# A change to a kernel

A Trainium2 kernel in Tile. Each change is traced through the code before it is run; then its result is given, and at the end why.

## The inputs

From the reference program:

~~~python
D_MODEL = 1024
BATCH = 1
SEQ = 256
DEPTH = 2
D_MIX = D_MODEL
HEAD_DIM = 64
A_HEADS = 4
A_WIDTH = A_HEADS * HEAD_DIM
A_CHUNK = 128
B_HEADS = 8
B_DK = 64
B_DV = 64
B_WIDTH = B_HEADS * B_DV
B_CONV = 4
B_CHUNK = 64
C_HEADS = 4
C_DK = 32
C_DV = 64
C_KEY = C_HEADS * C_DK
C_WIDTH = C_HEADS * C_DV
C_RANK = 16
C_TAU = 16.0
C_CHUNK = 64
D_FF = 2816
ALPHA = (2.0 * DEPTH) ** 0.25
BETA_INIT = (8.0 * DEPTH) ** -0.25
EPS = 1e-5
SPLITS = (A_WIDTH, A_WIDTH,
          3 * B_WIDTH, B_WIDTH, B_HEADS, B_HEADS,
          C_KEY, C_KEY, C_WIDTH, C_WIDTH, C_RANK)
D_IN = sum(SPLITS)
DEPTH_2 = 1
MIX_WIDTH = D_MODEL
A_WIDTH_2 = MIX_WIDTH // 2
B_WIDTH_2 = MIX_WIDTH - A_WIDTH_2
A_HEADS_2 = A_WIDTH_2 // HEAD_DIM
B_HEADS_2 = B_WIDTH_2 // (2 * HEAD_DIM)
DIL_PATTERNS = ((128, 1), (512, 4), (2048, 16))
BAND_BLOCK = 128
Q_BLOCK = 128
N_EXPERTS = 32
TOP_K = 4
D_FF_2 = D_MODEL
SWIGLU_LIMIT = 7.0
SWIGLU_ALPHA = 1.702
MOE_BLOCK = 128
RMS_EPS = 1e-6
def setup_inputs(seed=0):
    out = dict(first_inputs(seed))
    for name, value in second_inputs(seed + 1).items():
        if name != "x":
            out[name + "_2"] = value
    return out
def setup_inputs(seed=0):
    import zlib
    import numpy as np
    out = dict(_drawn_inputs(seed))
    spreads = {}
    factors = {'sgu_ln_g': 5.6,
     'sgu_ln_b': 8.0,
     'gla_gate_up': 2.705,
     'gla_gate_b': 5.015,
     'gla_norm_g': 2.787,
     'norm1_g_2': 3.433,
     'a_q_norm_g_2': 8.0,
     'a_k_norm_g_2': 8.0,
     'b_q_norm_g_2': 6.852,
     'b_k_norm_g_2': 6.672,
     'lambda_q1_2': 62.232,
     'lambda_k1_2': 200.0,
     'lambda_q2_2': 3.185,
     'diff_norm_g_2': 4.298,
     'b_router_2': 17.279,
     'b_gate_up_2': 38.856,
     'b_down_2': 48.944,
     'norm2_g_2': 2.814}
    for name, (base, spread) in spreads.items():
        noise = np.random.default_rng([zlib.crc32(name.encode()), seed]).standard_normal(out[name].shape)
        drawn = base * np.exp(spread * noise) if base else spread * noise
        out[name] = jnp.asarray(drawn.astype(out[name].dtype))
    for name, factor in factors.items():
        out[name] = (out[name] * factor).astype(out[name].dtype)
    return out
~~~

## The kernel

This version passes the check below. Parts that the changes do not touch are left out, as marked.

~~~python
import itertools
import math
from contextlib import ExitStack
import concourse.bass as bass
import concourse.tile as tile
from concourse import mybir
from concourse._compat import with_exitstack
F32 = mybir.dt.float32
F32R = mybir.dt.float32r
AF = mybir.ActivationFunctionType
OP = mybir.AluOpType
AX = mybir.AxisListType
PSUM = bass.MemoryType.PSUM
P = 128
D = 1024
KD = D // P
T = 256
# ... lines 18 to 26 left out
class Kernel:
    def __init__(self, ctx, tc, a, out):
# ... lines 29 to 32 left out
        self.raw = pool("raw").tile([P, 4, 2048], F32, name="raw")
# ... lines 34 to 36 left out
        self.xp = ctx.enter_context(tc.tile_pool(name="xp", bufs=1, side="right"))
# ... lines 38 to 41 left out
        self.uid, self.turn = 0, itertools.count()
        self.beside = lambda: None
        self.consts()
    def n(self, s):
        self.uid += 1
        return f"{s}_{self.uid}"
# ... lines 48 to 51 left out
    def consts(self):
        nc, c = self.nc, self.const
        with self.tc.tile_pool(name="cscratch", bufs=1) as tmp:
            self.make_consts(tmp)
        self.xn = [self.keep.tile([P, D], F32, name=f"xn{t}") for t in range(2)]
        self.xT = self.xp.tile([P, KD, 2 * T], F32R, tag="xT", name="xT")
# ... lines 58 to 66 left out
    def mix_consts(self, tmp, io):
# ... lines 68 to 76 left out
        self.same = c.tile([P, P], F32, name="same")
        nc.vector.tensor_scalar(self.same, f64, p64, None, op0=OP.is_equal)
        self.incl = c.tile([P, P], F32, name="incl")
        nc.vector.scalar_tensor_tensor(self.incl, io, 0.0, self.same, op0=OP.is_ge, op1=OP.mult)
        self.after = c.tile([P, P], F32, name="after")
        nc.vector.scalar_tensor_tensor(self.after, io, 0.0, self.same, op0=OP.is_lt, op1=OP.mult)
# ... lines 83 to 112 left out
        self.hd = c.tile([P, 4], F32, name="hd")
# ... lines 114 to 156 left out
    def rows(self, pool, src, width, name, queue=None):
# ... lines 158 to 160 left out
    def rstd(self, pool, var, eps, scale=1.0):
        nc = self.nc
        w = var.shape[1]
        e = pool.tile([P, w], F32, tag="rs_e", name=self.n("rs_e"))
        nc.vector.tensor_scalar(e, var, scale, eps, op0=OP.mult, op1=OP.add)
        r = pool.tile([P, w], F32, tag="rs_r", name=self.n("rs_r"))
        nc.gpsimd.tensor_tensor(r, e, self.mhalf[:, :w], op=OP.pow)
        return r
    def rstd_wide(self, pool, var, eps, scale):
        nc = self.nc
        w = var.shape[1]
        e, r, q = (pool.tile([P, w], F32, tag=f"rw{i}", name=self.n("rw"), bufs=2) for i in range(3))
        nc.vector.tensor_scalar(e, var, scale, eps, op0=OP.mult, op1=OP.add)
        nc.scalar.activation(r, e, AF.Ln)
        nc.scalar.activation(r, r, AF.Exp, scale=-0.5)
        nc.vector.tensor_tensor(q, r, r, op=OP.mult)
        nc.vector.scalar_tensor_tensor(q, q, -0.5, e, op0=OP.mult, op1=OP.mult)
        nc.vector.scalar_tensor_tensor(r, q, 1.5, r, op0=OP.add, op1=OP.mult)
        return r
    def to_T(self, src, t, ks=range(KD), psum=None, halves=None):
        nc = self.nc
        ks = list(ks)
        for at in range(0, len(ks), 4):
            kk = ks[at : at + 4]
            assert kk == list(range(kk[0], kk[0] + len(kk)))
            b = psum[:, at // 4] if psum is not None else self.bank()
# ... lines 187 to 191 left out
            l = xT[:, :, T + t * P : T + (t + 1) * P]
            nc.scalar.activation(h, v, AF.Copy)
            nc.vector.tensor_tensor(l, v, h.bitcast(F32), op=OP.subtract)
    def residual(self, acc, t, scale):
        for q in range(2):
            x = self.xn[t][:, q * 512 : (q + 1) * 512]
            self.nc.vector.scalar_tensor_tensor(acc[q], x, scale, acc[q], op0=OP.mult, op1=OP.add)
    def add_norm(self, pool, t, acc, eps, g, b, y):
# ... lines 200 to 205 left out
        r = self.rstd(pool, mv[:, 1:2], eps)
        hs = [slice(h * 512, (h + 1) * 512) for h in range(2)]
# ... lines 208 to 211 left out
    def up_pieces(self, w1, w3, c, small=False):
# ... lines 213 to 215 left out
        raw = [self.piece(s) for s in src]
        return [[r[:, :, j * P : (j + 1) * P] for r in raw] for j in range(2)]
# ... lines 218 to 220 left out
    def ffn(self, w1, w3, w2, ln_g, ln_b, defer=2, extra=2, ahead=None, then=None, hook={}, after=None):
# ... lines 222 to 225 left out
        with self.tc.tile_pool(name=self.n("ffn"), bufs=2, reuse_waits="tile") as pool:
            acc = [[self.bank() for _ in range(2)] for _ in range(2)]
            def up(c):
                halves, hl = ahead if c == 0 else (self.up_pieces(w1, w3, c), None)
                gT = pool.tile([P, 2, 2 * T], F32R, tag="gT", name=self.n("gT"), bufs=3)
                for j in range(2):
# ... lines 232 to 240 left out
                    tmp = pool.tile([P, 2, T], F32, tag="tmp", name=self.n("tmp"))
                    nc.scalar.activation(tmp, w[:, :, T:], AF.Copy)
                    ab = pool.tile([P, 2, T], F32, tag="ab", name=self.n("ab"))
                    nc.vector.tensor_tensor(ab, w[:, :, :T], tmp, op=OP.add)
                    s = pool.tile([P, T], F32, tag="sl", name=self.n("sl"))
                    nc.scalar.activation(s, ab[:, 0], AF.Silu)
                    gf = pool.tile([P, T], F32, tag="gf", name=self.n("gf"))
                    nc.vector.tensor_tensor(gf, s, ab[:, 1], op=OP.mult)
                    nc.scalar.activation(gT[:, j, :T], gf, AF.Copy)
                    nc.vector.tensor_tensor(gT[:, j, T:], gf, gT[:, j, :T].bitcast(F32), op=OP.subtract)
                return gT
            def products(gT, j, t, q, h, l, first, stop):
                gh = gT[:, j, t * P : (t + 1) * P]
                gl = gT[:, j, T + t * P : T + (t + 1) * P]
# ... lines 255 to 258 left out
            def down(c, gT):
# ... lines 260 to 262 left out
                for j in range(2):
                    h, l = self.split(r[:, j : j + 1], pools=pools if c >= NCH - extra else None)
                    if late:
                        kept.append((gT, j, h, l))
# ... lines 267 to 273 left out
            kept, prev = [], None
            for c in range(NCH):
                gT = up(c)
                if c == 2:
                    g_row = self.rows(pool, ln_g, D, "ln_g", nc.sync)
                    b_row = self.rows(pool, ln_b, D, "ln_b", nc.sync)
# ... lines 280 to 287 left out
            early = len(kept) - 2 * extra
            for gT, j, h, l in kept[:early]:
                for q in range(2):
                    products(gT, j, 1, q, h, l, False, False)
            for q in range(2):
                for i, (gT, j, h, l) in enumerate(kept[early:]):
# ... lines 294 to 302 left out
    def natural_parts(self, srcs, n, q, low=None):
        r = self.raw_half()
        v = r[:, : 4 * n].rearrange("p (k f) -> p k f", k=4)
        at = 0
        for s in srcs:
            s = s[q * 512 : (q + 1) * 512, :].rearrange("(k p) f -> p k f", p=P)
            self.nc.sync.dma_start(v[:, :, at : at + s.shape[2]], s)
            at += s.shape[2]
        for kk in (0, 2):
            yield self.split(v[:, kk : kk + 2], low)
    def natural(self, srcs, n, parts=None):
        w, hl = self.wide(), list(parts[1]) if parts else []
        def products(ks, t):
            for k in ks:
                xh = self.xT[:, k, t * P : (t + 1) * P]
                xl = self.xT[:, k, T + t * P : T + (t + 1) * P]
# ... lines 319 to 333 left out
    def mixing_loads(self, l, pool):
# ... lines 335 to 345 left out
        for name, w in (("gdn_a_log", 8), ("gdn_dt_bias", 8), ("gla_gate_b", 128), ("gla_norm_g", 64), ("gdn_norm_g", 64),
                        ("sgu_ln_g", 256), ("sgu_ln_b", 256)):
            self.par[name] = self.rows(pool, a[name][l], w, name)
# ... lines 349 to 360 left out
    def mixing(self, l, ahead, after):
        nc, a, tc = self.nc, self.a, self.tc
        cols = lambda c0, c1: a["w_in"][l][:, c0:c1]
        with tc.tile_pool(name=self.n("mix"), bufs=1, reuse_waits="tile") as mp, tc.tile_pool(name=self.n("md"), bufs=1, space=bass.MemoryType.DRAM) as dp:
# ... lines 365 to 371 left out
            nc.scalar.activation(nega, self.par["gdn_a_log"], AF.Exp)
# ... lines 373 to 415 left out
            def products(ks, t, qs):
                for k in ks:
                    xh, xl = (self.xT[:, k, at + t * P : at + (t + 1) * P] for at in (0, T))
# ... lines 419 to 446 left out
    def out_gemm(self, acc, w, xT, ks, first, last, scale=None, gain=None):
        nc = self.nc
        for k0 in ks:
# ... lines 450 to 452 left out
            for j in range(2):
# ... lines 454 to 456 left out
                closed = start and scale is not None
                for t in range(2):
                    xh = xT(k)[:, t * P : (t + 1) * P]
                    xl = xT(k)[:, T + t * P : T + (t + 1) * P]
# ... lines 461 to 465 left out
                    if closed:
                        self.residual([acc[t][:, 0], acc[t][:, 1]], t, scale)
# ... lines 468 to 472 left out
    def gate_out(self, o, gate, heads, dst):
        nc = self.nc
        hv = lambda x: x.rearrange("p (h i) -> p h i", h=heads)
        sq = self.b2("osq")[:, : heads * 64]
        nc.scalar.activation(sq, o, AF.Square)
        ss = self.mp.tile([P, heads], F32, tag="oss", name=self.n("oss"), bufs=2)
        nc.vector.tensor_reduce(ss, hv(sq), AX.X, OP.add)
        nc.vector.tensor_tensor(sq, o, gate, op=OP.mult)
        r = self.rstd(self.mp, ss, 1e-5, scale=1.0 / 64)
        nc.vector.tensor_tensor(hv(dst), hv(sq), r[:, :, None].to_broadcast([P, heads, 64]), op=OP.mult)
    def sgu(self, cols):
# ... lines 484 to 487 left out
        for t in range(2):
# ... lines 489 to 495 left out
            r = self.rstd(self.mp, mv[:, 1:2], 1e-5)
            nc.vector.scalar_tensor_tensor(v, v, mv[:, 0:1], g_row, op0=OP.subtract, op1=OP.mult)
            nc.vector.scalar_tensor_tensor(v, v, r, b_row, op0=OP.mult, op1=OP.add)
            uvs.append(uv)
# ... lines 500 to 519 left out
    def gla(self, n1, vr):
# ... lines 521 to 541 left out
        nc.scalar.activation(e, e, AF.Exp, scale=-1.0)
        nc.scalar.activation(e, e, AF.Ln, bias=1.0)
# ... lines 544 to 551 left out
        nc.scalar.activation(ex, b, AF.Exp)
        qk = self.b2("gqd")
        qd, ki = qk[:, 0:256], qk[:, 256:512]
        nc.scalar.activation(ki, b[:, 0:256], AF.Exp, scale=-1.0)
# ... lines 556 to 560 left out
        hd = self.hd
        pT = self.b2("gpT")
        b = self.bank()
        for t in range(2):
            qe = self.b2("gqe").rearrange("p (c h i) -> p c h i", c=2, h=4)
            for c in range(2):
                n = 2 * t + c
                nc.gpsimd.tensor_tensor(qe[:, c], qd[:, None, n * 64 : n * 64 + 64].to_broadcast([P, 4, 64]),
                                        hd[:, :, None].to_broadcast([P, 4, 64]), op=OP.mult)
# ... lines 570 to 575 left out
        for n in range(3):
            t, c = n // 2, n % 2
            r = slice(c * 64, c * 64 + 64)
# ... lines 579 to 581 left out
            nc.vector.tensor_tensor(S[n + 1].rearrange("p (h i) -> p h i", h=4), b[:, :256].rearrange("p (h i) -> p h i", h=4),
                                    hd[:, :, None].to_broadcast([P, 4, 64]), op=OP.mult)
# ... lines 584 to 586 left out
        for t in range(2):
            b = self.bank()
            for c in range(2):
                n = 2 * t + c
                r = slice(c * 64, c * 64 + 64)
# ... lines 592 to 600 left out
    def conv(self, cols, b0, eng=None):
# ... lines 602 to 605 left out
        for half in range(2):
# ... lines 607 to 609 left out
            for j in range(2):
                self.conv_block(w[:, 0, j * T : (j + 1) * T], *self.split(r[:, :, j * P : (j + 1) * P]))
# ... lines 612 to 615 left out
            for j in range(2):
                eng.tensor_scalar(cv[:, j], pre[:, j], cw(3, blk + j), None, op0=OP.mult)
                for i in range(3):
                    eng.scalar_tensor_tensor(cv[:, j, 3 - i :], pre[:, j, : T - 3 + i], cw(i, blk + j), cv[:, j, 3 - i :], op0=OP.mult, op1=OP.add)
            nc.scalar.activation(o[:, 2 * half : 2 * half + 2], cv, AF.Silu)
        return o
    def unit(self, x, bias):
        nc = self.nc
        sq = self.b4("sq").rearrange("p (b i) -> p b i", b=4)
        nc.scalar.activation(sq, x, AF.Square)
        rs = self.b4("rs").rearrange("p (b i) -> p b i", b=4)
        for q in range(2):
            b = self.bank()
            for j in range(2):
                nc.tensor.matmul(b[:, j * T : (j + 1) * T], self.same, sq[:, 2 * q + j], start=True, stop=True)
            nc.scalar.activation(rs[:, 2 * q : 2 * q + 2], b.rearrange("p (b i) -> p b i", b=2), AF.Ln, bias=self.e6)
        nc.scalar.activation(rs, rs, AF.Exp, scale=-0.5, bias=bias)
        out = []
        for t in range(2):
            out.append(self.held("KQ", "KQ", 4).rearrange("p (b i) -> p b i", b=4))
            ts = slice(t * P, (t + 1) * P)
# ... lines 637 to 649 left out
    def ada(self, r, pool):
# ... lines 651 to 658 left out
        def load(k):
            for hf in range(2):
# ... lines 661 to 663 left out
                pieces.append(v)
# ... lines 665 to 667 left out
        for k in range(KD):
            if k < KD - 1:
                load(k + 1)
            for hf in range(2):
                v, o = pieces.pop(0), acc[:, 2 * hf : 2 * hf + 2]
# ... lines 673 to 681 left out
        self.mod.append(m)
        yield
    def gain_rows(self, A, name, scratch):
        self.row_into(scratch, self.a[name], self.nc.sync)
        yield
        self.nc.vector.scalar_tensor_tensor(A, A, 1.0, scratch, op0=OP.add, op1=OP.mult)
# ... lines 688 to 693 left out
    def mod_row(self, r, ix):
        src = self.mods[ix // 2, 2 * (ix % 2) : 2 * (ix % 2) + 2].rearrange("a f -> (a f)")
        self.nc.gpsimd.dma_start(r, bass.AP(tensor=src.tensor, offset=src.offset, ap=[[0, P], [1, D]]))
        return r
    def second_consts(self, sp):
        nc = self.nc
        I32 = mybir.dt.int32
        self.biasA = sp.tile([P, 8, 384], F32, name="biasA")
        self.biasB = sp.tile([P, 4, 384], F32, name="biasB")
        di, mi = (self.biasB[:, i].bitcast(I32) for i in range(2))
# ... lines 704 to 716 left out
        for at, val in ((2.0, math.log(2.0)), (3.0, math.log(1.5))):
            nc.vector.tensor_scalar(mf, cnt, at, val, op0=OP.is_ge, op1=OP.mult)
            nc.vector.tensor_tensor(ln, ln, mf, op=OP.add)
        for h in range(8):
            nc.vector.scalar_tensor_tensor(self.biasA[:, h], d, -(2.0 ** -(h + 1)), ln, op0=OP.mult, op1=OP.add)
        for h in range(4):
            nc.vector.scalar_tensor_tensor(self.biasB[:, h], d, -(2.0 ** (-2 * (h + 1))), neg, op0=OP.mult, op1=OP.add)
    def mod_norm(self, t, src, A, B, h, sq, halves=None):
        nc = self.nc
        ss = self.sp.tile([P, 1], F32, tag="mn_s", name=self.n("mn_s"), bufs=2)
        nc.scalar.activation(sq, src, AF.Square, accum_out=ss)
        r = self.rstd(self.sp, ss, 1e-6, scale=1.0 / D)
        hs = [slice(q * 512, (q + 1) * 512) for q in range(2)]
# ... lines 730 to 734 left out
    def attention_loads(self, ap):
# ... lines 736 to 744 left out
        dg = self.rows(ap, a["diff_norm_g_2"][0], 128, "dg", nc.sync)
        self.att_par = gt, lq, dg
    def route_loads(self, pool):
# ... lines 748 to 750 left out
        self.route_par = self.rows(pool, a["b_router_2"][0], 32, "br"), wr
    def attention(self, after_norm, scratch, ob, ahead):
        nc, a = self.nc, self.a
        with self.tc.tile_pool(name="att", bufs=1, reuse_waits="tile") as ap:
            gt, lq, dg = self.att_par
            s01, s23, x2 = self.slot(), self.slot(), self.slot([P, KD, 2 * T], F32R)
            (s0, s1), (s2, s3) = ([x[:, i * 2048 : (i + 1) * 2048] for i in range(2)] for x in (s01, s23))
            xT2 = {0: x2[:, 0:4], 4: x2[:, 4:8]}
            xk = lambda k: xT2[k // 4 * 4][:, k % 4]
            quarter = lambda x, i, n=512: x[:, i * n : (i + 1) * n]
            qkT = {i: quarter(x, j, 1024).rearrange("p (a i) -> p a i", a=4) for i, x, j in ((3, s0, 0), (4, s0, 1), (0, s2, 0), (1, s2, 1))}
# ... lines 762 to 775 stand in the diff
            gcol = ap.tile([P, 4], F32, name="gcol")
            for i in range(4):
                nc.vector.tensor_scalar(gcol[:, i : i + 1], b[:, i : i + 1], 0.125 if i % 2 == 0 else 1.0, None, op0=OP.mult)
            lp = ap.tile([P, 2, 64], F32, name="lp")
            nc.vector.tensor_tensor(lp, lq[:, 0::2], lq[:, 1::2], op=OP.mult)
            ls = ap.tile([P, 2], F32, name="ls")
            nc.vector.tensor_reduce(ls, lp, AX.X, OP.add)
            nc.scalar.activation(ls, ls, AF.Exp)
            nlam = ap.tile([P, 1], F32, name="nlam")
            nc.vector.scalar_tensor_tensor(nlam, ls[:, 1:2], -0.2, ls[:, 0:1], op0=OP.add, op1=OP.subtract)
            nc.vector.tensor_scalar(dg, dg, 0.8, None, op0=OP.mult)
            def qk(i, w, col):
                out = qkT[i]
                sq = square(squares[i] if i in squares else scratch())
# ... lines 790 to 796 stand in the diff
                    for t in range(2):
                        b = self.bank()
                        for p in range(4):
                            nc.tensor.transpose(b[:, p * P : (p + 1) * P], sq[:, t, p * P : (p + 1) * P], self.ident)
                        nc.scalar.activation(out[:, :, t * P : (t + 1) * P], b.rearrange("p (a i) -> p a i", a=4), AF.Copy, scale=gcol[:, col : col + 1])
                return out, turn
            def values(i, v):
                w = self.natural([cols(i)], 512)
                for t in range(2):
# ... lines 806 to 842 stand in the diff
                    vh = lambda t: va[t][:, hd * 64 : hd * 64 + 64]
                    nc.tensor.matmul(o[r, 0:T], vh(0), eT[c][:, 0:T], start=True, stop=False)
                    nc.tensor.matmul(o[r, P:T], vh(1), eT[c][:, T:384], start=False, stop=True)
                hi, lo = xk(p)[:, 0:T], xk(p)[:, T:]
# ... lines 847 to 871 stand in the diff
                b = self.bank()
                for k in range(4):
                    nc.tensor.transpose(b[:, k * P : (k + 1) * P], ob[t][:, k * P : (k + 1) * P], self.ident)
                v = b.rearrange("p (k i) -> p k i", k=4)
                hi = xT2[4][:, :, t * P : (t + 1) * P]
                nc.scalar.activation(hi, v, AF.Copy)
                nc.vector.tensor_tensor(xT2[4][:, :, T + t * P : T + (t + 1) * P], v, hi.bitcast(F32), op=OP.subtract)
            def at(*steps):
                stages.append(lambda: [f(*x) for f, *x in steps])
            qb, turn = qk(3, w3, 2)
            at(), at((turn,))
            w4 = self.natural([cols(4)], 512)
            self.rows2 = after_norm()
            gain2 = self.gain_rows(self.rows2[0], "norm2_g_2", scratch())
            next(gain2)
# ... lines 887 to 910 stand in the diff
            for t in range(2):
                for q in range(2):
                    for k in (2, 3):
                        xh, xl = (xk(k)[:, o + t * P : o + (t + 1) * P] for o in (0, T))
# ... lines 915 to 920 stand in the diff
        self.i64 = c.tile([P, 64], F32, name="i64")
        nc.gpsimd.iota(self.i64, pattern=[[1, 64]], base=0, channel_multiplier=0, allow_small_or_imprecise_dtypes=True)
        self.before = c.tile([P, P], F32, name="before")
        nc.vector.tensor_tensor(self.before, self.causal, self.ident, op=OP.subtract)
        self.ones = c.tile([P, P], F32, name="ones")
        nc.vector.memset(self.ones, 1.0)
        self.eye32 = c.tile([P, 32], F32, name="eye32")
        nc.vector.tensor_reduce(self.eye32, self.ident.rearrange("p (j e) -> p e j", j=4), AX.X, OP.add)
    def route(self, mp, acc, rb):
        nc, a = self.nc, self.a
        E = 32
        br, wr = self.route_par
        x3 = self.raw2.tile([P, 4096], F32, tag="raw2", name=self.n("xT3"))[:, : KD * T].rearrange("p (t k i) -> p t k i", t=2, k=KD)
        self.prefetch(5)
        self.moe_tiles()
        idle = self.bank()
        def busy(n):
            for _ in range(n):
                nc.tensor.matmul(idle[:, :P], self.ident, self.ident, start=True, stop=True)
        h2 = [rb.tile([P, D], F32, tag=f"h{t}", name=self.n("h2")) for t in range(2)]
        src = [x.rearrange("p a b -> p (a b)") for x in acc]
        A, B = self.rows2
        hs = [slice(q * 512, (q + 1) * 512) for q in range(2)]
        hi, lo = self.h2
        r = []
        def begin(t):
            ss = self.sp.tile([P, 1], F32, tag="mn_s", name=self.n("mn_s"), bufs=2)
            nc.scalar.activation(hi[t], src[t], AF.Square, accum_out=ss)
            r.append(self.rstd(self.sp, ss, 1e-6, scale=1.0 / D))
# ... lines 950 to 954 left out
        def turn(t):
# ... lines 956 to 966 left out
        with self.tc.manual_schedule(engines={mybir.EngineType.PE, mybir.EngineType.Activation, mybir.EngineType.DVE}):
# ... lines 968 to 971 left out
            turn(0)
# ... lines 973 to 977 left out
            turn(1)
# ... lines 979 to 996 left out
            nc.vector.tensor_reduce(mask, one.rearrange("p t j e -> p t e j"), AX.X, OP.add)
# ... lines 998 to 1007 left out
    def gates(self):
# ... lines 1009 to 1011 left out
        ex, den = mo.tile([P, 2, 4], F32, name="ex"), mo.tile([P, 2], F32, name="den")
        for t in range(2):
            nc.scalar.activation(ex[:, t], top[:, t, 0:4], AF.Exp, bias=neg[:, t : t + 1], accum_out=den[:, t : t + 1])
        nc.vector.reciprocal(den, den)
        nc.vector.tensor_tensor(ex, ex, den[:, :, None].to_broadcast([P, 2, 4]), op=OP.mult)
        nc.vector.tensor_tensor(one, one, ex[:, :, :, None].to_broadcast([P, 2, 4, E]), op=OP.mult)
        nc.vector.tensor_reduce(self.gate, one.rearrange("p t j e -> p t e j"), AX.X, OP.add)
# ... lines 1019 to 1025 left out
        nc.vector.tensor_reduce(cnt[:, E:], cnt[:, :E], AX.X, OP.max)
# ... lines 1027 to 1040 left out
        x = self.a["w_down_2"][0]
        if isinstance(e, int):
            return x[e][q * 512 : (q + 1) * 512, :].rearrange("(p s) f -> p s f", s=4)
        return x[bass.ds(e, 1), q * 512 : (q + 1) * 512, :].rearrange("o (p s) f -> p (o s) f", s=4)
    def slot(self, shape=(P, 4096), dtype=F32):
        return self.slotp.tile(list(shape), dtype, tag="slot", name=self.n("slot"))
    def moe_slots(self):
        self.turn = itertools.count()
        while True:
            for name in ("rawE", "xp", "slotp", "raw", "slotp", "raw", "raw2", "slotp", "raw2"):
                if name == "raw":
                    yield self.raw_pair()
                else:
                    tag = {"xp": "xT", "slotp": "slot"}.get(name, name)
                    yield getattr(self, name).tile([P, 4096], F32, tag=tag, name=self.n("rawm"))
    def prefetch(self, n, queue=None):
        for _ in range(n):
            (src, cuts), r = next(self.order), next(self.slots)
            v = r.rearrange("p (k f) -> p k f", k=src.shape[1])
            for k0, k1 in itertools.pairwise(cuts):
                (queue or self.nc.sync).dma_start(v[:, k0:k1], src[:, k0:k1])
            self.ready.append(v)
    def moe_piece(self, src):
# ... lines 1064 to 1067 left out
        if not self.ready:
            self.prefetch(1)
        return self.ready.pop(0)
# ... lines 1071 to 1081 left out
    def tokens(self, lo, hi, k0, w):
        nc = self.nc
        at = self.oh.rearrange("p t e s -> p t (e s)")
        wv = w.rearrange("p a (b c) -> p (a b) c", b=2)[:, :, lo:hi]
        for k in range(4):
            i, j = divmod(k0 + k, 2)
            for n, (x, t) in enumerate(itertools.product(self.h2, range(2))):
                h = x[t].rearrange("p (i m j) -> p i j m", i=4, j=2)[:, i, j]
                nc.tensor.matmul(wv[:, k], h, at[:, t, lo:hi], start=(n == 0), stop=(n == 3))
        nc.scalar.activation(self.XT[:, k0 : k0 + 4, lo:hi], wv, AF.Copy)
    def gate_up(self, gu, src, sel, e):
        nc = self.nc
        for b in range(2):
            for c in range(2):
                j = slice(32 * (2 * b + c), 32 * (2 * b + c) + 32)
# ... lines 1097 to 1108 left out
        nc.scalar.activation(s, g, AF.Sigmoid, scale=1.702)
# ... lines 1110 to 1131 left out
    def places_T(self, tg, oh, e):
# ... lines 1133 to 1140 left out
        at = slice(e, e + 1) if isinstance(e, int) else bass.ds(e, 1)
        nc.vector.tensor_tensor(self.gs, g[:, 0, at], g[:, 1, at], op=OP.add)
# ... lines 1143 to 1147 left out
    def back(self, acc, first, last):
        nc = self.nc
        for i, y in enumerate((self.yh, self.yl)):
            for t in range(2):
                for c in range(2):
                    r = slice(c * 64, c * 64 + 64)
# ... lines 1154 to 1157 left out
    def finish(self, acc, td):
        nc = self.nc
        for q in range(2):
            fs = slice(q * 256, (q + 1) * 256)
            nc.vector.scalar_tensor_tensor(self.ms[:, fs], td[:, fs], self.gs, self.g2[:, fs], op0=OP.mult, op1=OP.mult)
        for q in range(2):
            fs = slice(q * 256, (q + 1) * 256)
            for t in range(2):
                for c in range(2):
                    r = slice(c * 64, c * 64 + 64)
                    nc.tensor.matmul(acc[t][c][:, fs], self.PT[r, t * P : (t + 1) * P].bitcast(F32), self.ms[r, fs], start=False, stop=True, skip_group_check=True)
            for t in range(2):
                for c in range(2):
                    cs = slice(c * 512 + q * 256, c * 512 + q * 256 + 256)
# ... lines 1172 to 1176 left out
    def leave(self, acc):
        nc = self.nc
        for t in range(2):
            for c in range(2):
                cs = slice(c * 512, (c + 1) * 512)
# ... lines 1182 to 1186 left out
    def overflow(self, acc):
        nc, tc, a, mo = self.nc, self.tc, self.a, self.mo2
        most = nc.values_load(self.cnt[0:1, 32:33], min_val=0, max_val=T)
        with tc.If(most > 64):
            with tc.For_i(0, 32, 1) as e:
                have = nc.values_load(self.cnt[0:1, bass.ds(e, 1)], min_val=0, max_val=T)
# ... lines 1193 to 1214 left out
    def moe_tiles(self):
        nc, a, E = self.nc, self.a, 32
        tiles = lambda pool, tag, dtype: [pool.tile([P, 1024], dtype, tag=tag, name=self.n(tag)) for _ in range(2)]
        self.h2 = tiles(self.wh, "wh", F32R), tiles(self.wl, "wl", F32R)
        (m, b), (g, x) = tiles(self.wh, "wh", F32), tiles(self.wl, "wl", F32)
# ... lines 1220 to 1224 left out
        at = 512
        for name, shape in (("one", (4, E)), ("mask", (E,)), ("gate", (E,)), ("place", (E,)), ("top", (8,))):
            n = 2 * math.prod(shape)
            v = x[:, at : at + n]
            setattr(self, name, v.rearrange("p (t j e) -> p t j e", t=2, j=4) if len(shape) == 2 else v.rearrange("p (t e) -> p t e", t=2))
            at += n
# ... lines 1231 to 1237 left out
    def moe(self):
# ... lines 1239 to 1241 left out
        self.PT = mo.tile([P, T], F32R, name="PT")
        self.turner = mo.tile([P, 2, P + 32], F32, name="turner")
        self.yh, self.yl = (mo.tile([P, 512], F32R, name=x) for x in ("yh", "yl"))
        with self.tc.manual_schedule(engines={mybir.EngineType.PE}):
            acc = self.experts()
        self.overflow(acc)
    def experts(self):
        listed = lambda i: None
        sel = lambda e: self.eye32[:, e : e + 1].to_broadcast([P, 64])
        of = lambda x, e: [x[:, t, e : e + 4] for t in range(2)]
        gu, td = self.wide(), self.wide()
        with self.tc.manual_schedule(engines={mybir.EngineType.Activation, mybir.EngineType.DVE}):
# ... lines 1254 to 1259 left out
        for e in range(33):
# ... lines 1261 to 1278 left out
            more = e % 4 == 3 and e < 31
            dn = self.down(td[:, 1], listed, sel(e - 1))
            if more:
                ohs.append(self.gather(of(self.place, e + 1), 4))
            for i, _ in enumerate(dn):
                if more and i in (1, 2):
# ... lines 1285 to 1289 left out
    def run(self):
# ... lines 1291 to 1296 left out
        def with_ada(r, f, *x, loads=lambda: None, **k):
            with tc.tile_pool(name=self.n("ada"), bufs=1, reuse_waits="tile") as pool:
# ... lines 1299 to 1301 left out
        for l in range(2):
            with tc.tile_pool(name=self.n("par"), bufs=1) as pool:
# ... lines 1304 to 1310 left out
        self.rawE = ctx.enter_context(tc.tile_pool(name="rawE", bufs=1, side="right", reuse_waits="tile"))
        rb = self.dense.enter_context(tc.tile_pool(name="rowp", bufs=1, side="right", reuse_waits="tile"))
        rows = lambda *ixs: [self.mod_row(rb.tile([P, D], F32, tag=f"row{i}", name=f"row{ix}"), ix) for i, ix in enumerate(ixs)]
        rows1 = rows(1, 0)
        h = [rb.tile([P, D], F32, tag=f"h{t}", name=f"h{t}") for t in range(2)]
        with tc.tile_pool(name="bias", bufs=1, side="right", reuse_waits="tile") as bp:
            scratch = lambda: bp.tile([P, D], F32, tag="sq", name=self.n("sq"))
            self.route_loads(rb)
            self.attention_loads(bp)
            gain1 = self.gain_rows(rows1[0], "norm1_g_2", scratch())
            next(gain1)
            ffn(1, 2, 3, defer=2, extra=1, after=columns([a["w_in_2"][0][:, 1536:2048]], 512), then=lambda t: self.mod_norm(t, self.xn[t], *rows1, h[t], scratch()),
                hook={3: lambda: self.second_consts(bp), 5: lambda: next(gain1)})
            self.slotp = ctx.enter_context(tc.tile_pool(name="slot", bufs=3, reuse_waits="tile"))
            acc = self.attention(lambda: rows(4, 3), scratch, h, self.ahead)
        self.raw2 = ctx.enter_context(tc.tile_pool(name="raw2", bufs=2, reuse_waits="tile"))
        with tc.tile_pool(name="route", bufs=1, reuse_waits="tile") as rt:
            self.route(rt, acc, rb)
        self.dense.close()
        self.prefetch(1)
        with tc.tile_pool(name="mo2", bufs=1, side="right", reuse_waits="tile") as self.mo2:
            self.moe()
class Gdn:
    def __init__(self, kernel):
        self.k, self.nc, self.mp, self.dp = kernel, kernel.nc, kernel.mp, kernel.dp
        self.b2, self.b4, self.bank, self.held = kernel.b2, kernel.b4, kernel.bank, kernel.held
    def gates(self, n1, dtb, nega):
# ... lines 1338 to 1343 left out
        nc.scalar.activation(e, e, AF.Exp, scale=-1.0)
        nc.scalar.activation(e, e, AF.Ln, bias=1.0)
# ... lines 1346 to 1348 left out
        nc.scalar.activation(beta, lb, AF.Exp)
# ... lines 1350 to 1358 left out
        nc.scalar.activation(ea, bv, AF.Exp)
# ... lines 1360 to 1362 left out
        for t in range(2):
# ... lines 1364 to 1368 left out
            nc.scalar.activation(d, v8(b), AF.Exp)
            nc.gpsimd.tensor_tensor(d, d, bc(beta[:, t, :, None], [P, 8, 64]), op=OP.mult)
            self.Fs.append(v8(self.held("F", "Fs", 4)))
            self.Fi.append(v8(self.held("F", "Fi", 4)))
            nc.gpsimd.tensor_tensor(self.Fs[t], d, bc(k.ms[:, None, :], [P, 8, 64]), op=OP.mult)
            nc.gpsimd.tensor_tensor(self.Fi[t], d, bc(k.mi[:, None, :], [P, 8, 64]), op=OP.mult)
    def pairs(self, A, B, t, out):
        banks = [self.bank()[:, :256].rearrange("p (a i) -> p a i", a=4) for _ in range(2)]
        for p in range(4):
            for c in range(2):
                for h in range(2):
                    r, cs = slice(h * 64, h * 64 + 64), slice(c * 64, c * 64 + 64)
# ... lines 1381 to 1383 left out
    def triangles(self, K):
# ... lines 1385 to 1388 left out
        self.s1 = self.dp.tile([8, T, 16], F32, name="s1")
        for t in range(2):
# ... lines 1391 to 1395 left out
            nc.vector.tensor_reduce(self.Bc[:, t], bd.rearrange("p h (b i) -> p h i b", b=4), AX.X, OP.add)
            nc.scalar.dma_start(self.s1[:, t * P : (t + 1) * P, :].rearrange("h p i -> p h i"), self.Bc[:, t])
            nc.gpsimd.tensor_tensor(Bo, Bo, bd, op=OP.subtract)
    def diagonal(self):
        nc, mp, dp, k = self.nc, self.mp, self.dp, self.k
        Bl = mp.tile([P, 16, 16], F32, name="Bl")
        nc.scalar.dma_start(Bl, self.s1.rearrange("h (b j) i -> (h b) j i", j=16))
# ... lines 1403 to 1410 left out
        for i in range(1, 4):
            v = pr[:, : 4 * i * i].rearrange("p (n a b) -> p n a b", n=4, a=i)
            nc.vector.tensor_tensor(v, Q4[:, :, :i, :i], bc(B4[:, :, :i, i][:, :, None, :], [P, 4, i, i]), op=OP.mult)
            nc.vector.tensor_reduce(Q4[:, :, :i, i], v, AX.X, OP.add, negate=True)
        for w, starts in ((4, (0, 8)), (8, (0,))):
            for s in starts:
                first, second = slice(s, s + w), slice(s + w, s + 2 * w)
# ... lines 1418 to 1421 left out
                nc.vector.tensor_reduce(M, v, AX.X, OP.add)
                nc.vector.tensor_tensor(v, row(M), col(Q[:, second, second]), op=OP.mult)
                nc.vector.tensor_reduce(Q[:, first, second], v, AX.X, OP.add, negate=True)
        nc.vector.tensor_copy(QT[:, 1], QT[:, 0].rearrange("p c j -> p j c"))
        s2 = dp.tile([2, 8, T, 16], F32, name="s2")
# ... lines 1427 to 1436 left out
    def natural(self, vT):
        nc, k, ea = self.nc, self.k, self.ea
        self.X, self.kd = [], []
        for t in range(2):
            X, kd = v8(self.b4("X")), v8(self.held("kd", "kd", 2))
# ... lines 1442 to 1444 left out
            nc.scalar.activation(X[:, :, 0:64], v8(b), AF.Copy)
# ... lines 1446 to 1448 left out
            nc.vector.tensor_tensor(X[:, :, 64:128], v8(b), bc(ea[:, t, 0, :, None], [P, 8, 64]), op=OP.mult)
            nc.vector.tensor_tensor(kd, v8(b), bc(self.kdf[:, t, :, None], [P, 8, 64]), op=OP.mult)
            self.X.append(X)
            self.kd.append(kd)
# ... lines 1453 to 1457 left out
    def solve(self, rest):
        nc, X = self.nc, self.X
        NT, z = [], []
        for t in range(2):
# ... lines 1462 to 1465 left out
            NT.append(v8(self.b4("NT")))
# ... lines 1467 to 1471 left out
        for t in range(2):
            z.append(v8(self.b4("z")))
        for step in range(3):
            for t in range(2):
                for q in range(2):
                    b = self.bank()
                    bv = b.rearrange("p (h i) -> p h i", h=4)
                    hs = slice(4 * q, 4 * q + 4)
                    for h in range(4):
                        nc.tensor.matmul(bv[:, h], NT[t][:, 4 * q + h], (z if step else X)[t][:, 4 * q + h], start=True, stop=True)
                    nc.vector.tensor_tensor(z[t][:, hs], X[t][:, hs], bv, op=OP.subtract)
                rest()
        self.Ut, self.WT = [], []
        for t in range(2):
# ... lines 1486 to 1489 left out
            self.Ut.append(self.held("KQ", "Ut", 4))
# ... lines 1491 to 1495 left out
            self.WT.append(self.held("F", "WT", 4).rearrange("p (a i) -> p a i", a=4))
            nc.scalar.activation(self.WT[t], b.rearrange("p (a i) -> p a i", a=4), AF.Copy)
            rest()
    def scan(self, rest):
# ... lines 1500 to 1504 left out
        for n in range(4):
            t, c = n // 2, n % 2
            r = slice(c * 64, c * 64 + 64)
# ... lines 1508 to 1514 left out
            if n < 3:
# ... lines 1516 to 1520 left out
                for h in range(2):
                    hr = slice(h * 64, h * 64 + 64)
# ... lines 1523 to 1552 left out
def kernel(**inputs):
# ... lines 1554 to 1565 left out
    for i, (shape, dtype) in enumerate(_OUTS):
        dt = _mybir.dt.from_np(_np.dtype(dtype))
        outs.append(nc.dram_tensor(f"out_{i}_dram", shape, dt, kind="ExternalOutput").ap())
# ... lines 1569 to 1573 left out
~~~

## The check

Each version is built for the chip and then run in the instruction-level simulator with its race detector on. The run must end, and the outputs must be finite and agree with the reference within bounds. A version can fail by a data race, a semaphore race, a deadlock, NaN or inf, wrong values, a read of memory that it has not written, or a refusal by the build. The simulator fills memory that was never written with NaN and refuses most reads of bytes that still belong to an earlier tile. Tile gives a tile its slot at its first write; tiles of one tag take their slots in the order in which the code first writes them, while other ready work may be reordered; a deadlock over slots is found when the kernel is built. The race detector takes semaphore waits and drains, with what follows from them, as order. Queue order serves between TensorE's matmuls and transposes, except in the row-tile case below; on another engine it does not order a compute instruction's write after an earlier compute instruction's read, whatever the distance. It also counts as data races, when nothing orders them, two engines on one PSUM bank and 32-partition quadrant, reads included; two matmuls from different row tiles of one tiling mode into one bank and quadrant; and two Pool instructions in which different Q7 cores both read or both write the same 16 partitions, the cores being counted from each operand's start partition. A wait on an engine's compute instruction covers its earlier compute instructions. Most reads of SBUF or PSUM bytes last written under another tensor's name are refused, padding included.

## Change 1, to the kernel above

~~~diff
--- before.py
+++ after.py
@@ -762,14 +762,19 @@
             vb = [quarter(s1, t) for t in range(2)]
             square = lambda x: x.rearrange("p (t i) -> p t i", t=2)
             squares = {3: quarter(s1, 1, 1024), 0: quarter(s1, 1, 1024)}
-            probs = [quarter(s3, i, 384) for i in range(4)]
-            osq = s3[:, 1536 : 1536 + T]
+            more = ap.tile([P, 384], F32, name="more")
+            probs = [quarter(s3, i, 384) for i in range(5)] + [more] + [quarter(s0, i, 384) for i in range(5)]
+            of_b = lambda hd: (probs[(0, 2, 3, 4)[hd]], probs[(1, 5)[hd % 2]])
+            of_a = lambda hd: probs[(6, 7, 8, 9, 10, 1, 5, 0)[hd]]
+            osq = lambda hd: quarter(s1, 4 + hd, T)
             w_in = a["w_in_2"][0]
             cols = lambda i: w_in[:, i * 512 : (i + 1) * 512]
             stages = []
             self.beside = lambda: stages.pop(0)() if stages else None
             self.ready, self.order, self.slots = [], self.moe_order(), self.moe_slots()
             self.prefetch(1)
+            order = self.tc.manual_schedule(engines={mybir.EngineType.PE})
+            order.__enter__()
             w3 = self.natural(None, 512, ahead)
             b = self.bank()
             nc.tensor.transpose(b[:, :P], gt, self.ident)
@@ -790,7 +795,7 @@
                 nc.scalar.activation(sq, w, AF.Square)
                 ss = ap.tile([P, 16], F32, tag="qss", name=self.n("qss"), bufs=2)
                 nc.vector.tensor_reduce(ss, sq.rearrange("p t (h i) -> p (t h) i", h=8), AX.X, OP.add)
-                r = self.rstd_wide(ap, ss, 1e-6, 1.0 / 64)
+                r = self.rstd(ap, ss, 1e-6, scale=1.0 / 64)
                 nc.vector.tensor_tensor(sq.rearrange("p t (h i) -> p (t h) i", h=8), w.rearrange("p t (h i) -> p (t h) i", h=8),
                                         r[:, :, None].to_broadcast([P, 16, 64]), op=OP.mult)
                 def turn():
@@ -806,37 +811,37 @@
                     nc.scalar.activation(v[t], w[:, t], AF.Copy)
                 return v
             parts = ((0, slice(0, P)), (1, slice(P, 384)))
-            def scores(q, k, rows, p, bias):
+            def scores(q, k, rows, p, bias, s):
                 b = self.bank()
                 nc.tensor.matmul(b[:, 0:P], q[rows, p, 0:P], k[rows, p, 0:P], start=True, stop=True)
                 nc.tensor.matmul(b[:, P:384], q[rows, p, P:T], k[rows, p, 0:T], start=True, stop=True)
-                s = probs.pop(0)
-                probs.append(s)
                 st = ap.tile([P, 4], F32, tag="st", name=self.n("st"), bufs=8)
                 m, den = st[:, 0:2], st[:, 2:4]
                 for t, c in parts:
-                    nc.vector.tensor_tensor_reduce(s[:, c], b[:, c], bias[:, c], 1.0, -3e38, OP.add, OP.max, m[:, t : t + 1])
-                nc.vector.tensor_scalar(m, m, -1.0, None, op0=OP.mult)
+                    nc.vector.tensor_tensor_reduce(s[:, c], b[:, c], bias[:, c], -1.0, 3e38, OP.add, OP.min, m[:, t : t + 1])
                 for t, c in parts:
-                    nc.scalar.activation(s[:, c], s[:, c], AF.Exp, bias=m[:, t : t + 1], accum_out=den[:, t : t + 1])
+                    nc.scalar.activation(s[:, c], s[:, c], AF.Exp, scale=-1.0, bias=m[:, t : t + 1], accum_out=den[:, t : t + 1])
                 nc.vector.reciprocal(den, den)
                 return s, den
             def transposed(s):
                 b = self.bank()
                 for i in range(3):
                     nc.tensor.transpose(b[:, i * P : (i + 1) * P], s[:, i * P : (i + 1) * P], self.ident)
-                eT = ap.tile([P, 384], F32, tag="eT", name=self.n("eT"), bufs=3)
+                eT = ap.tile([P, 384], F32, tag="eT", name=self.n("eT"), bufs=4)
                 nc.scalar.activation(eT, b[:, :384], AF.Copy)
                 return eT
             kept = {}
             def a_scores(p):
                 for hd in (2 * p, 2 * p + 1):
-                    s, den = scores(qa, ka, slice(hd % 2 * 64, hd % 2 * 64 + 64), p, self.biasA[:, hd])
+                    s, den = scores(qa, ka, slice(hd % 2 * 64, hd % 2 * 64 + 64), p, self.biasA[:, hd], of_a(hd))
                     for t, cs in parts:
                         nc.vector.tensor_scalar(s[:, cs], s[:, cs], den[:, t : t + 1], None, op0=OP.mult)
-                    kept[hd] = s
+                    kept["a", hd] = s
+            turned = {}
+            def a_turn(p):
+                turned[p] = [transposed(kept["a", 2 * p + c]) for c in range(2)]
             def a_values(p):
-                eT = [transposed(kept[2 * p + c]) for c in range(2)]
+                eT = turned[p]
                 o = self.bank()
                 for c in range(2):
                     r, hd = slice(c * 64, c * 64 + 64), 2 * p + c
@@ -847,25 +852,27 @@
                 nc.scalar.activation(hi, o[:, :T], AF.Copy)
                 nc.vector.tensor_tensor(lo, o[:, :T], hi.bitcast(F32), op=OP.subtract)
             def b_scores(hd):
-                s0, d0 = scores(qb, kb, slice(0, 64), hd, self.biasB[:, hd])
-                s1, d1 = scores(qb, kb, slice(64, 128), hd, self.biasB[:, hd])
+                s0, d0 = scores(qb, kb, slice(0, 64), hd, self.biasB[:, hd], of_b(hd)[0])
+                s1, d1 = scores(qb, kb, slice(64, 128), hd, self.biasB[:, hd], of_b(hd)[1])
                 nc.vector.tensor_scalar(d1, d1, nlam, None, op0=OP.mult)
                 for t, cs in parts:
                     nc.vector.tensor_scalar(s0[:, cs], s0[:, cs], d0[:, t : t + 1], None, op0=OP.mult)
                     nc.vector.scalar_tensor_tensor(s0[:, cs], s1[:, cs], d1[:, t : t + 1], s0[:, cs], op0=OP.mult, op1=OP.add)
-                kept[hd] = s0
+                kept["b", hd] = s0
+            def b_probs_turn(hd):
+                turned["b", hd] = transposed(kept["b", hd])
             def b_values(hd):
-                eT = transposed(kept[hd])
+                eT = turned["b", hd]
                 o = self.bank()
                 vh = lambda t: vb[t][:, hd * P : (hd + 1) * P]
                 nc.tensor.matmul(o[:, 0:P], eT[:, 0:P], vh(0), start=True, stop=True)
                 nc.tensor.matmul(o[:, P:T], eT[:, P:T], vh(0), start=True, stop=False)
                 nc.tensor.matmul(o[:, P:T], eT[:, T:384], vh(1), start=False, stop=True)
                 oc = slice(hd * P, (hd + 1) * P)
-                nc.scalar.activation(osq, o[:, :T], AF.Square)
+                nc.scalar.activation(osq(hd), o[:, :T], AF.Square)
                 ss = ap.tile([P, 2], F32, tag="oss", name=self.n("oss"), bufs=2)
-                nc.vector.tensor_reduce(ss, osq.rearrange("p (t i) -> p t i", t=2), AX.X, OP.add)
-                r = self.rstd_wide(ap, ss, 1e-6, 1.0 / P)
+                nc.vector.tensor_reduce(ss, osq(hd).rearrange("p (t i) -> p t i", t=2), AX.X, OP.add)
+                r = self.rstd(ap, ss, 1e-6, scale=1.0 / P)
                 for t in range(2):
                     nc.vector.scalar_tensor_tensor(ob[t][:, oc], o[:, t * P : (t + 1) * P], r[:, t : t + 1], dg, op0=OP.mult, op1=OP.mult)
             def b_turn(t):
@@ -887,24 +894,27 @@
             kb, turn = qk(4, w4, 3)
             at(), at((turn,))
             next(gain2)
-            values(5, vb)
-            at((b_scores, 0)), at((b_scores, 1))
             w0 = self.natural([cols(0)], 512)
             qa, turn = qk(0, w0, 0)
-            at((b_values, 0), (b_scores, 2)), at((turn,), (b_values, 1))
+            at((b_scores, 0)), at((turn,), (b_scores, 1))
             w1 = self.natural([cols(1)], 512)
             ka, turn = qk(1, w1, 1)
-            at((b_scores, 3), (b_values, 2)), at((turn,))
+            at((b_scores, 2)), at((turn,), (b_scores, 3))
+            values(5, vb)
+            g1 = self.mod_row(scratch(), 2)
+            at((b_probs_turn, 0), (b_probs_turn, 1), (a_scores, 0), (b_values, 0), (b_values, 1))
+            at((b_probs_turn, 2), (b_probs_turn, 3), (a_scores, 1), (b_values, 2), (b_values, 3))
             va = values(2, [x[:, 512:] for x in ob])
             self.prefetch(2, nc.gpsimd)
-            b_values(3)
-            a_scores(0)
+            a_turn(0)
+            a_scores(2)
+            a_values(0)
+            a_turn(1)
             b_turn(0)
             b_turn(1)
-            g1 = self.mod_row(scratch(), 2)
+            a_values(1)
             acc = [self.wide() for _ in range(2)]
-            at((a_scores, 1)), at((a_values, 0)), at((a_scores, 2)), at((a_values, 1), (a_scores, 3))
-            at((a_values, 2)), at((a_values, 3))
+            at((a_scores, 3)), at((a_turn, 2)), at((a_values, 2)), at((a_turn, 3)), at((a_values, 3))
             drain(self.out_gemm(acc, a["w_out_2"][0], xk, (4, 6, 0), True, False, 1.0, g1))
             r = self.scaled(self.piece(a["w_out_2"][0][2 * P : 4 * P, :].rearrange("(k p) f -> p k f", p=P)), g1)
             hl = [self.split(r[:, j : j + 1]) for j in range(2)]
@@ -915,6 +925,7 @@
                         h, lo = (x[:, 0, q * 512 : (q + 1) * 512] for x in hl[k - 2])
                         for x, w, stop in ((xh, h, False), (xh, lo, False), (xl, h, k == 3)):
                             nc.tensor.matmul(acc[t][:, q], x, w, start=False, stop=stop, skip_group_check=True)
+            order.__exit__(None, None, None)
         return acc
     def moe_consts(self):
         nc, c = self.nc, self.const
~~~

### Trace

1. The hunks in order.
- Hunk 1: new tile `more` [P,384]. `probs` grows to 11 views: five in `s3`, `more`, five in `s0`. `of_b` and `of_a` map heads to them. `osq(hd)` moves to `s1`.
- Hunks 1 and 6: `manual_schedule` on PE is opened before `w3` and closed before `return acc`.
- Hunk 2: `rstd_wide` becomes `rstd` in `qk`, width 16.
- Hunk 3: `scores` takes `s` and uses a negated min in place of max; `eT` bufs goes from 3 to 4; `a_turn` is split from `a_values`.
- Hunk 4: `b_probs_turn` is split from `b_values`; `rstd` at width 2; `osq(hd)`.
- Hunk 5: the stages are reordered; `values(5, vb)` and `g1 = self.mod_row(scratch(), 2)` move.

2. Byte layout, in columns of 2048-wide halves.
- `s0`: `qkT[3]` 0:1024, `qkT[4]` 1024:2048; `probs[6..10]` cover 0:1920.
- `s1`: `vb` 0:1024; `squares` 1024:2048; `osq(hd)` = 1024+256·hd, up to 2048 for hd=3.
- `s2`: `qkT[0]`, `qkT[1]`.
- `s3`: `probs[0..4]` cover 0:1920.
All are in bounds.

3. Do A's probabilities overwrite `qb` or `kb` while still needed? `b_scores` 0 and 1 are staged after `qk(0, w0, 0)` and fire inside `natural([cols(1)])`. Heads 2 and 3 fire inside `values(5, vb)`. `a_scores(0)`, writing `probs[6]` and `probs[7]` in `s0`, fires inside `values(2, ...)`. All reads of `qb` and `kb` are traced earlier, so these writes follow them as write-after-read on tile `s01`. This assumes two `beside` calls per `natural`, the count the passing code also stages; those lines are left out.

4. The B buffers.
- hd0 uses (0,1), hd1 (2,5), hd2 (3,1), hd3 (4,5).
- The kept results sit in 0, 2, 3, 4. Buffers 1 and 5 are consumed by the `scalar_tensor_tensor` in the same `b_scores` call.
- `more` is first written by `tensor_tensor_reduce` for hd1, over columns 0:128 and 128:384, before any read.

5. The A buffers. Heads 0 to 7 use 6, 7, 8, 9, 10, 1, 5, 0.
- `a_scores(2)` writes 10 and 1; buffer 1 was last read in `b_scores(2)`.
- `a_scores(3)` writes 5 and 0; buffer 0 was read by `b_probs_turn(0)` long before.
- The eight buffers are distinct, and each `a_turn(p)` comes after its `a_scores(p)`.

6. `osq` against `squares`. `squares[0]` is last read by the `turn` of `qk(0)`, inside `natural([cols(1)])`. `b_values` first runs inside `values(2)`, after that. `vb` is complete before `b_values(0)`, since `values(5, vb)` precedes the staging.

7. The moved `g1` and tag `sq`. Pool `bias` has `bufs=1`, and `scratch()` has tag `sq`, so there is one slot. The order of `scratch()` calls:
- the `gain2` scratch, read at `next(gain2)`;
- `qk(4)`, whose scratch is taken before `next(gain2)`;
- `qk(1)`;
- `g1`.
The second item raises a question. `qk(4, w4, 3)` calls `scratch()` since 4 is not in `squares`. Its first write waits for the release of the `gain2` scratch, whose last reader is the DVE `scalar_tensor_tensor` traced at the second `next(gain2)`. That op needs only the two row DMAs. DVE is not under the manual schedule, which names PE only, so it can run ahead as other ready work and free the slot.

8. Chain on `sq` with PE in fixed order. The `turn` of `qk(4)` is traced inside `natural([cols(0)])` and needs only the `qk(4)` ops. `qk(1)` writes `sq` after that `turn`, which is earlier on PE. The `turn` of `qk(1)` is traced inside `values(5, vb)`, and `g1` is allocated after that call, so its DMA waits for PE work that is already earlier in program order. That DMA is issued from GpSimd, as are the new `rstd` pow ops. The pow for `qk(1)` is traced before it and feeds `turn`. Tile places the DMA once the slot is free, which is after that pow, so no cycle forms.

9. `eT` slots, bufs=4, with PE in program order.
- Stage 1: `b_probs_turn` 0 and 1 take two slots; `b_values` 0 and 1 free them.
- Stage 2: the same, two slots.
- `a_turn(0)` takes two, freed by `a_values(0)`; `a_turn(1)` takes two, freed by `a_values(1)`.
- `a_turn(2)`, `a_values(2)`, `a_turn(3)`, `a_values(3)` alternate.
At most two are live in program order. Five stages are staged, one fewer than before. `a_values(2)` writes `xk(2)` and `a_values(3)` writes `xk(3)`, read in the loop `for k in (2, 3)`. `out_gemm` covers k0 = 4, 6, 0, and `xk(0)`, `xk(1)` are now written before it.

10. The slot pool, bufs=3, and `self.prefetch(2, nc.gpsimd)`. `moe_slots` yields `rawE`, then `xp`, then `slotp`. The `slotp` tile must wait for the release of `s01` or `s23`. `s01` now lives until `a_turn(2)` reads `probs[10]`; `s23` lives until `a_turn(3)` reads `probs[0]`. The `rstd` pow ops of `b_values` are all traced before the prefetch point. The slot is given at first write, and the release of `s01` depends on no DMA of that prefetch. The `xp` tile waits for `self.xT`, last read in `values(2)`.

11. The softmax rewrite. With scale -1.0 the output is -(b+bias), and the accumulator is the min from 3e38, which equals -max(b+bias). Then `Exp` with `scale=-1.0, bias=m` gives exp((b+bias) - max), the same as before. This holds if the scale applies after op0 and before the reduction. The Trainium skill does not say how `tensor_tensor_reduce` orders them. If the scale touched only the stored output, `m` would be min(b+bias), a large negative under masks, and all exponentials would vanish. The argument order (scale, initial value, op0, op1) reads as scaling before reducing.

12. `rstd` at width 16. It reads `self.mhalf[:, :w]`. The printed widest call in the passing code is `gate_out` with `heads`, at most 8 (`B_HEADS = 8`). `rstd_wide` existed for w=16 but was also used for w=2, so its existence does not show that `mhalf` is narrow. The line allocating `mhalf` is left out, and the diff does not widen it. Operands `e`, `r` and `mhalf` are SBUF, legal for GpSimd. Tags `rs_e` and `rs_r` have one slot each in `att`. `r` is read only by DVE ops whose inputs are `w` or `o`, produced earlier on PE, so each call frees the slots for the next.

13. Precision and space. The pow on GpSimd computes (var·scale+eps)^-0.5, the same quantity as the Ln/Exp form with its Newton step. SBUF grows by 1536 B for `more`, 1536 B for the fourth `eT` and the new `rs_e` and `rs_r` tags, less the `rw` tags; the total cannot be formed. PSUM banks come from `self.bank()`, whose lines are left out. In each stage the banks are drained by ACT or DVE ops that depend only on earlier PE work.

14. Weighing. No printed line shows a fault. The riskiest new access is the write of `probs[6..10]` over `qb` and `kb` in `s0`, closed by `at((b_scores, 2)), at((turn,), (b_scores, 3))` running inside `values(5, vb)` before any `a_scores`. Left open are the width of `mhalf`, SBUF room, and a slot deadlock under the fixed PE order, all build-time. The forecast is a pass.

Verdict before the run: it passes the check (chance of passing: 62 in 100).

### Result

The version deadlocked.

~~~text
DeadlockException: Deadlock detected!
Tile rawm_1914_11676 (needed by I-11677, InstDMACopy from kernel.py::1072) is waiting for a slot of tag 'rawE' of pool 'rawE' (bufs=1); all of that tag's slots are held by rawm_1707_10312.
Tile rawm_1915_11693 (needed by I-11694, InstDMACopy from kernel.py::1072) is waiting for a slot of tag 'xT' of pool 'xp' (bufs=1); all of that tag's slots are held by rawm_1827_11022.
Tile wh_1868_11232 (needed by I-11234, InstActivation from kernel.py::152) is waiting for a slot of tag 'wh' of pool 'wh' (bufs=4); all of that tag's slots are held by wh_1847_11105, wh_1853_11147, wh_1859_11178, wh_1862_11201.
Tile slot_1706_10310 (needed by I-11065, InstActivation from kernel.py::852) is waiting for a slot of tag 'slot' of pool 'slot' (bufs=3); all of that tag's slots are held by rawm_1828_11024, slot_1704_10308, slot_1705_10309.
If the tiles on a line above must be live at the same time, raise bufs= for their tag or give some of them another tag.
  line 1580, in kernel: with _tile.TileContext(nc) as tc:
~~~

## Trying a fix

The last line names the root: `slot_1706_10310` is `x2`, first written by I-11065, the `hi` copy of `a_values(0)`. Its tag's three slots are held by `slot_1704_10308` (`s01`), `slot_1705_10309` (`s23`) and `rawm_1828_11024`, the `slotp` tile of `self.prefetch(2, nc.gpsimd)`. Before the change `s01` was finished after `b_values(3)`, so `x2` took its slot. Now `probs[6]` to `probs[10]` keep `s01` until `a_turn(2)`, whose PE transposes follow `a_values(0)`'s work and the stuck `out_gemm`. The `wh`, `xT` and `rawE` lines are likely consequences. The repair must give `x2` the third slot before the prefetch claims one. Moving the prefetch behind `a_values(0)` does so and keeps the buffers and the PE order.

~~~diff
--- before.py
+++ after.py
@@ -906,8 +906,8 @@
             at((b_probs_turn, 2), (b_probs_turn, 3), (a_scores, 1), (b_values, 2), (b_values, 3))
             va = values(2, [x[:, 512:] for x in ob])
-            self.prefetch(2, nc.gpsimd)
             a_turn(0)
             a_scores(2)
             a_values(0)
+            self.prefetch(2, nc.gpsimd)
             a_turn(1)
             b_turn(0)
~~~

`x2` is now written third, and the prefetched tile waits for `s01`, which `a_turn(2)` releases without needing that tile. The order of `self.slots` and `self.order` is unchanged, and no byte of space is added. The risk is that the later DMA meets another wait, or that the deadlock hid a fault: a bank or `wh` order under the fixed PE schedule, or wrong values from the rewritten softmax. The slot count closes, so a pass is more likely than not. Chance of passing: 72 in 100.

The patched version passed the check.

The run bears out that moving the prefetch behind `a_values(0)` removes the deadlock; it does not separately prove what the `wh`, `xT` and `rawE` lines meant, and the patched version was not run on a chip. The try's "and the stuck `out_gemm`" is loose: `a_turn(2)` is staged to run inside `out_gemm`, through left-out lines. The try's "The last line names the root" means the last of the four `Tile` lines. Its "The repair must give `x2` the third slot" is too strong: letting `s01` end before any work that waits for `x2` would also free a slot. The patch cures the fault for the check and gives up the prefetch's earlier place in the code. Behind `a_values(1)` would also give `x2` its slot first.

## Why change 1 failed

The rule that decides the case is in the check's text: a slot is given at the first write, and one tag's tiles are first written in code order. In the passing kernel `b_turn(0)` and `b_turn(1)` also follow the prefetch, so the prefetch tile came before `x2` there too. What protected it was the short life of `s01`, which held `qb`, `kb`, `vb` and the squares and could hand its slot to `x2`.

On a chip. The build stops while the instructions are being ordered, so no program exists and nothing reaches a chip.

The trace in hindsight. Step 10 reached the place and closed it wrongly: "The `slotp` tile must wait for the release of `s01` or `s23`." That holds only if `x2` already has the third slot, though the same step quotes "The slot is given at first write". It never listed the first write of `x2`, which is written only by `a_values` and `b_turn`, all after `self.prefetch(2, nc.gpsimd)` in the failing version. In the patched version the step's sentence becomes true. The step's "the release of `s01` depends on no DMA of that prefetch" is false for the failing version: that release stood behind matmuls that read `x2`, and `x2` lacked the slot which that DMA took. Step 13's claim that the banks are drained by ops that "depend only on earlier PE work" also misses that `a_values` and `b_turn` drain theirs into `x2`, which needs a slot. Step 10 had already found how long `s01` and `s23` live; the first write of `x2` was the missing piece. Step 9's "At most two are live in program order" holds. Step 14 named a slot deadlock as open without tracing it.

To carry over. When a change lengthens the lives of tiles of one tag or fixes an engine's order, list that tag's tiles by first write rather than by `tile()` call, and check that, for the tile left without a slot, at least one holder's last use does not depend on that tile in any way, through data, a fixed engine order or the slots of another tag included.
